# A change to a kernel

A Trainium2 kernel in raw Bass. Each change is traced through the code before it is run; then its result is given, and at the end why.

## The inputs

From the reference program:

~~~python
D_MODEL = 1024
BATCH = 1
SEQ = 512
DEPTH = 1
MIX_WIDTH = D_MODEL
ATT_WIDTH = MIX_WIDTH // 2
RWKV_WIDTH = MIX_WIDTH - ATT_WIDTH
HD_ATT = 64
H_ATT = ATT_WIDTH // HD_ATT
HD_RWKV = 64
H_RWKV = RWKV_WIDTH // HD_RWKV
Q_LORA = 256
KV_LATENT = 128
IDX_HEADS = 8
IDX_DIM = 64
TOPK_MAX = 256
Q_BLOCK = 128
NUM_BUCKETS = 32
MAX_DISTANCE = 128
DECAY_LORA = 64
AAA_LORA = 64
GATE_LORA = 160
GN_EPS = 64e-5
ATT_COLS = Q_LORA + KV_LATENT + IDX_DIM + IDX_HEADS
RWKV_COLS = 3 * RWKV_WIDTH + DECAY_LORA + AAA_LORA + GATE_LORA
IN_COLS = ATT_COLS + RWKV_COLS
D_FF = -(-8 * D_MODEL // 768) * 256
NORM_EPS = 1e-6
DEPTH_2 = 2
CHUNK = 64
RMS_EPS = 1e-6
D_FF_2 = 2816
POOL_WINDOWS = (2, 4, 8, 16)
POOL_GROUP = D_MODEL // 8
POOL_WIDTH = POOL_GROUP * len(POOL_WINDOWS)
FOX_HEADS = 8
FOX_HEAD_DIM = D_MODEL // (2 * FOX_HEADS)
FOX_WIDTH = FOX_HEADS * FOX_HEAD_DIM
AB_IN = POOL_WIDTH + 3 * FOX_WIDTH + FOX_HEADS
AB_MIX = POOL_WIDTH + FOX_WIDTH
MLA_HEADS = 16
MLA_V = 64
def setup_inputs(seed=0):
    out = dict(first_inputs(seed))
    for name, value in second_inputs(seed + 1).items():
        if name != "x":
            out[name + "_2"] = value
    return out
def setup_inputs(seed=0):
    import zlib
    import numpy as np
    out = dict(_drawn_inputs(seed))
    spreads = {}
    factors = {'mix_post_norm': 2.98,
     'ffn_post_norm': 3.696,
     'q_norm': 4.289,
     'kv_norm': 4.446,
     'idx_k_norm': 4.831,
     'w_decay_up': 8.0,
     'a0': 3.581,
     'k_k': 8.0,
     'k_a': 3.007,
     'ln_x_gain': 4.314,
     'ln_x_bias': 8.0,
     'mla_q_norm_2': 8.0,
     'mla_kv_norm_2': 8.0}
    for name, (base, spread) in spreads.items():
        noise = np.random.default_rng([zlib.crc32(name.encode()), seed]).standard_normal(out[name].shape)
        drawn = base * np.exp(spread * noise) if base else spread * noise
        out[name] = __import__('jax').numpy.asarray(drawn.astype(out[name].dtype))
    for name, factor in factors.items():
        out[name] = (out[name] * factor).astype(out[name].dtype)
    return out
~~~

## The kernel

This version passes the check below. Parts that the changes do not touch are left out, as marked.

~~~python
import math
from collections import namedtuple
from contextlib import ExitStack
import numpy as np
import concourse.bass as bass
from concourse import mybir
F32 = mybir.dt.float32
F32R = mybir.dt.float32r
I32 = mybir.dt.int32
ALU = mybir.AluOpType
ACT = mybir.ActivationFunctionType
AX = mybir.AxisListType
P = 128
T = 512
D = 1024
KD = D // P
F = 2816
KF = F // P
HD = 64
TB = T // P
C = 64
# ... lines 22 to 29 left out
WC = 256
# ... lines 31 to 39 left out
ROWS_A = (("ada_b", 48), ("mix_pre_norm", 8), ("c", 8), ("mix_post_norm", 8), ("ffn_pre_norm", 8), ("ffn_post_norm", 8),
          ("q_norm", 2), ("kv_norm", 1), ("w0", 4), ("a0", 4), ("k_k", 4), ("k_a", 4), ("r_k", 4),
          ("ln_x_gain", 4), ("ln_x_bias", 4))
ROWS_B = (("norm_ffn_2", 32), ("norm_mix_2", 16), ("norm_final_2", 8), ("mla_q_norm_2", 2), ("mla_kv_norm_2", 1),
# ... lines 44 to 46 left out
    at, out = base, {}
# ... lines 48 to 51 left out
COL, _end = columns(ROWS_A, 0)
_colb, PAR_W = columns(ROWS_B, P)
COL.update(_colb)
FIRST_ROWS = 3
N_A, N_B, N_1 = (sum(n for _, n in rows) for rows in (ROWS_A, ROWS_B, ROWS_A[:FIRST_ROWS]))
# ... lines 57 to 63 left out
class Plan:
    def __init__(self):
        self.segments, self.order, self.n, self.mark, self.splits = {}, [], 0, 0, 0
    def add(self, name, count, src, marks=2, split=True, frees=None, halves=False):
# ... lines 68 to 74 left out
    def place(self):
        halves = [(r // 2 - 2 * RING, r, None) for r in range(2 * RING)]
        self.slots, self.before, self.parts, self.count, self.half = [], [], [], [], []
        loaded = [0] * 2 * RING
        for s in self.order:
            for c in range(s["count"]):
# ... lines 81 to 83 left out
                half = bool(s["halves"])
# ... lines 85 to 110 left out
class Core:
    def __init__(self, nc, ctx, io, plan):
        self.nc, self.ctx, self.io, self.plan = nc, ctx, io, plan
        sb = lambda name, shape, dt=F32: ctx.enter_context(nc.sbuf_tensor(name, shape, dt))
        sem = lambda name: ctx.enter_context(nc.semaphore(name))
        self.const = sb("const", [P, CONST_W])
        self.par = sb("par", [P, PAR_W])
        self.mod = sb("mod", [P, 48])
        self.coef = sb("coef", [P, 64])
        self.x_squares, self.post_inv, self.next_inv, self.last_pair = (self.coef[:, a:b] for a, b in ((56, 60), (40, 44), (44, 48), (48, 50)))
        self.x = sb("x", [P, KD, T])
        self.h = sb("h", [P, KD, T])
        self.warm = sb("warm", [P, 1])
# ... lines 124 to 126 left out
        self.banks = ctx.enter_context(nc.psum_tensor("bank", [P, 8, 512], F32))
        self.bank = [self.banks[:, i, :] for i in range(8)]
        self.loaded = [sem(f"chunk_loaded{i}") for i in range(2 * RING)]
        self.tiles_done, self.high_done, self.low_done = sem("tiles_done"), sem("high_done"), sem("low_done")
# ... lines 131 to 136 left out
    def k(self, name):
        a, b = CONST[name]
        return self.const[:, a:b]
    def p(self, name, i=0):
        return self.par[:, COL[name] + i:COL[name] + i + 1]
    def keep_clock(self, pe, bank, n):
        for _ in range(n):
            pe.matmul(bank[:, 0:P], self.k("ident"), self.k("ident"), start=True, stop=True)
    def stream(self, sp, upto):
        for n in range(self.issued, min(upto, self.plan.n)):
            for old in self.plan.before[n]:
                o = self.plan.at(old)
                if o["frees"]:
                    sp.wait_ge(*self.released[old])
                elif o["split"]:
                    sp.wait_ge(self.low_done, o["split0"] + old - o["n0"] + 1)
                else:
                    sp.wait_ge(self.tiles_done, self.plan.used(old))
            self.load(sp, n)
        self.issued = max(self.issued, min(upto, self.plan.n))
    def raw(self, n):
        r = self.plan.slots[n]
        return self.ring[:, r // 2, r % 2 * SLOT // 2:SLOT if not self.plan.half[n] else (r % 2 + 1) * SLOT // 2]
    def wait_loaded(self, e, n):
        e.wait_ge(self.loaded[self.plan.slots[n]], self.plan.count[n])
    def load(self, sp, n):
        at = 0
# ... lines 164 to 169 left out
class SumOfSquares:
    def __init__(self, K, st, tag, src, dst, bank):
        self.K, self.src, self.dst, self.bank = K, src, dst, bank
        self.s_sq, self.s_add, self.s_sum = st.sems(f"{tag}_squared", f"{tag}_added", f"{tag}_summed")
    def square(self, k):
        self.K.nc.scalar.activation(self.dst[k], self.src[k], ACT.Square).then_inc(self.s_sq, 1)
# ... lines 176 to 185 left out
        K, d = self.K, self.dst
# ... lines 187 to 194 left out
        K = self.K
        K.nc.scalar.activation(K.warm[:, :], K.k("eps")[:, 0:1], ACT.Sqrt)
class Rstd:
    def __init__(self, K, st, tag, bank, out, width, sums=None):
        self.K, self.bank, self.out, self.width, self.sums = K, bank, out, width, sums
        self.col = st.sb(f"{tag}_root", [P, TB])
        self.value = K.bank[out][:, :]
        self.s_root, self.s_inv, self.s_out = st.sems(f"{tag}_root", f"{tag}_inverse", f"{tag}_spread")
    def root(self, act):
        K = self.K
        if self.sums:
            act.wait_ge(self.sums.s_sum, 1)
        K.nc.scalar.activation(self.col[:, :], K.bank[self.bank][:, 0:TB], ACT.Sqrt, bias=K.k("eps")[:, 0:1],
                               scale=1.0 / self.width).then_inc(self.s_root, 1)
# ... lines 209 to 212 left out
        K = self.K
# ... lines 214 to 222 left out
    def __init__(self, K, st, gain, exact=False):
        self.K, self.gain, self.exact = K, gain, exact
        self.s_sq, self.s_hh, self.s_lo, self.s_acc = st.sems("next_squared", "next_high", "next_low", "next_squares_added")
    def scalar(self, k):
        K = self.K
# ... lines 228 to 232 left out
        K = self.K
# ... lines 234 to 238 left out
        K = self.K
# ... lines 240 to 246 left out
class PostNorm:
    def __init__(self, K, st, coef, acc, sq):
        self.K, self.coef, self.acc, self.sq, self.col = K, coef, acc, sq, st.sb("post_col", [P, TB])
        self.s_sq, self.s_sum, self.s_root, self.s_inv, self.s_spread, self.s_x = st.sems(
            "post_squared", "post_summed", "post_root", "post_inverse", "post_spread", "x")
    def squares(self, act, prev):
        K = self.K
# ... lines 254 to 258 left out
        K = self.K
# ... lines 260 to 274 left out
    def root(self, act):
        K = self.K
# ... lines 277 to 281 left out
    def scale(self, dve, k):
        K = self.K
# ... lines 284 to 288 left out
        K = self.K
        K.nc.vector.tensor_tensor(K.x[:, k, :], K.bank[4 + 2 * (k % 2)][:, :], K.x[:, k, :], ALU.add).then_inc(self.s_x, 1)
class MixSums:
    def __init__(self, K, st, coef, room):
        self.K, self.coef = K, coef
        self.acc, self.sq, self.scaled, self.cross = room[0:3], room[3:5], room[5:7], room[7:9]
        self.s_h, self.s_sq, self.s_cross, self.s_acc, self.s_pair, self.s_own, self.s_sum, self.s_root = st.sems(
            "h", "squared", "crossed", "added", "pair", "own_sums", "sums", "root")
    def scalar(self, n, bank):
        K, act = self.K, self.K.nc.scalar
# ... lines 299 to 307 left out
        K = self.K
# ... lines 309 to 314 left out
        K, c = self.K, self.coef(KD - 1)
# ... lines 316 to 330 left out
        K, last, ones = self.K, (KD - 1) % 2, self.K.k("ones")
# ... lines 332 to 347 left out
    def root(self, act):
        K = self.K
# ... lines 350 to 354 left out
class MixNorm:
    def __init__(self, K, st, coef, gain, shift):
        self.K, self.coef, self.gain, self.shift = K, coef, gain, shift
        self.s_u, self.s_root, self.s_inv, self.s_post, self.s_norm, self.s_h = st.sems(
            "new_squares", "root", "inverse", "post_spread", "norm_spread", "normed")
    def spread(self, pe):
        K = self.K
        for col, bank, s, first in ((K.post_inv, 5, self.s_post, None), (K.next_inv, 7, self.s_norm, self.s_inv)):
# ... lines 363 to 368 left out
        K, v = self.K, self.K.nc.vector
# ... lines 370 to 379 left out
    def root(self, act):
        K = self.K
        act.wait_ge(self.s_u, 1)
        K.nc.scalar.activation(K.next_inv, K.next_inv, ACT.Sqrt, bias=K.k("eps")[:, 0:1], scale=1.0 / D).then_inc(self.s_root, 1)
# ... lines 384 to 387 left out
        K, v = self.K, self.K.nc.vector
# ... lines 389 to 403 left out
    def __init__(self, K, sec, st, first, defer=None, post=None, source=None, mix=None, given=None):
        self.K, self.nc, self.defer, self.source = K, K.nc, defer, source
# ... lines 406 to 426 left out
        self.s_hh, self.s_hl, self.s_hl2 = st.sems("feat_high", "feat_low_even", "feat_low_odd")
    def high(self, act, name, r, words=SLOT):
        K, s = self.K, self.K.plan.segments[name]
# ... lines 430 to 441 left out
        K, s = self.K, self.K.plan.segments[name]
# ... lines 443 to 455 left out
        K, c = self.K, self.nc.scalar.copy
# ... lines 457 to 471 left out
        K = self.K
# ... lines 473 to 480 left out
        K = self.K
# ... lines 482 to 493 left out
        K, source, c = self.K, self.source, self.nc.scalar.copy
# ... lines 495 to 498 left out
        for at, k in enumerate(source.order):
# ... lines 500 to 505 left out
        K, source, v = self.K, self.source, self.nc.vector
        n = self.pieces
        source.make(dve, source.order[0])
        for at, k in enumerate(source.order):
# ... lines 510 to 525 left out
        K, s = self.K, self.K.plan.segments[name]
# ... lines 527 to 540 left out
        K = self.K
# ... lines 542 to 556 left out
        K, v = self.K, self.nc.vector
# ... lines 558 to 582 left out
        K = self.K
# ... lines 584 to 586 left out
        K = self.K
# ... lines 588 to 591 left out
        K = self.K
# ... lines 593 to 602 left out
        K = self.K
# ... lines 604 to 612 left out
    def feature(self, pe, k, wait, cols=slice(0, T)):
# ... lines 614 to 631 left out
    last, n = None, 0
# ... lines 633 to 640 left out
        last = pe.matmul(out, al, bh, start=False, stop=stop and cur is None)
# ... lines 642 to 663 left out
        last = pe.matmul(out, a, b, start=start and n == 0, stop=stop and n == len(pairs) - 1)
    return last
def stage(K, name):
# ... lines 667 to 678 left out
    st.sb = lambda n, shape, dt=F32: st.enter_context(nc.sbuf_tensor(f"{name}_{n}", shape, dt))
# ... lines 680 to 682 left out
    def __init__(self, K, name, hidden=False):
        self.K, self.st, self.parts, self.act = K, stage(K, name), [], None
# ... lines 685 to 742 left out
class Modulation:
    def __init__(self, K, st, name, first, at=0, count=None, rows=(6, 7), turned=5):
        self.K, self.nc, self.name, self.first = K, K.nc, name, first
        self.seg = K.plan.segments[name]
        self.at, self.count, self.rows, self.turned = at, count or self.seg["count"], rows, turned
        self.row = st.sb("row", [P, 2, WC])
        self.zero = st.sb("mod_zero", [P, WC])
        self.s_silu, self.s_row, self.s_turned, self.s_clear = st.sems("silu_c", "row_out", "row_turned", "mod_cleared")
    def begin(self, pe):
        K = self.K
# ... lines 753 to 755 left out
        if self.first == 0:
            pe.wait_ge(self.s_silu, 1)
    def turn(self, pe, r):
        K = self.K
        pe.wait_ge(self.s_row, r - self.at + 1)
        for m in range(2):
            at = self.first + 2 * r + m
            last = pe.matmul(K.bank[self.turned][:, at:at + 1], self.row[:, r % 2, m * P:(m + 1) * P], K.k("ones")[:, 0:1], start=True, stop=True)
        last.then_inc(self.s_turned, 1)
    def chunk(self, pe, r):
        K = self.K
# ... lines 767 to 769 left out
        for half in range(2):
# ... lines 771 to 774 left out
        last.then_inc(K.tiles_done, 1)
# ... lines 776 to 784 left out
    def silu(self):
        K = self.K
        self.nc.scalar.activation(K.coef[:, 0:8], K.par[:, COL["c"]:COL["c"] + 8], ACT.Silu).then_inc(self.s_silu, 1)
    def clear(self):
        self.nc.vector.memset(self.zero[:, :], 0.0).then_inc(self.s_clear, 1)
    def row_out(self, act, r):
        K = self.K
        act.wait_ge(K.tiles_done, self.seg["mark0"] + r + 1)
        self.nc.scalar.activation(self.row[:, r % 2, :], K.bank[self.rows[r % 2]][:, 0:WC], ACT.Copy).then_inc(self.s_row, 1)
    def vector(self, dve):
        K, v, mod, coef = self.K, self.nc.vector, self.K.mod, self.K.coef
        par = lambda name: K.par[:, COL[name]:COL[name] + KD]
# ... lines 797 to 802 left out
class ModulationSums:
    BANK = 6
    def __init__(self, K, st, R, name, first, at, count):
        self.K, self.R, self.nc, self.first = K, R, K.nc, first
        self.seg = K.plan.segments[name]
        self.at, self.count = at, count
        self.row = st.sb("mod_rows", [P, WC])
        self.s_clear, self.s_row, self.s_turned = st.sems("mod_cleared", "mod_row", "mod_turned")
    def clear(self, dve):
        K, R, v = self.K, self.R, self.nc.vector
# ... lines 813 to 817 left out
            v.tensor_tensor(R.sel[:, :], K.k("ident")[:, 0:n], K.k("ident")[:, 32:32 + n], ALU.add)
            for g in (2, 3):
                dve.drain()
                v.tensor_tensor(R.sel[:, :], R.sel[:, :], K.k("ident")[:, 32 * g:32 * g + n], ALU.add)
        v.memset(K.bank[self.BANK][:, 0:WC], 0.0)
        dve.drain()
        v.memset(self.row[:, 0:1], 0.0).then_inc(self.s_clear, 1)
    def chunk(self, pe, r):
        K, n, last_r = self.K, self.seg["n0"] + self.at + r, self.count - 1
# ... lines 827 to 830 left out
        for half in range(2):
            for g in range(4):
                k = 4 * half + g
                last = pe.matmul(K.bank[self.BANK][32 * g:32 * g + self.count, 0:WC], self.R.pad[:, k, last_r - r:last_r - r + self.count],
                                 w[:, k, :], start=r == half == 0, stop=r == last_r and half == 1)
        last.then_inc(K.tiles_done, 1)
    def row_out(self, act):
        act.wait_ge(self.K.tiles_done, self.seg["mark0"] + self.at + self.count)
        self.nc.scalar.copy(self.row[:, :], self.K.bank[self.BANK][:, 0:WC]).then_inc(self.s_row, 1)
    def turn(self, pe):
        pe.wait_ge(self.s_row, 1)
        for m in range(2):
            at = WC + m * self.count
            last = pe.matmul(self.K.bank[self.BANK][:, at:at + self.count], self.row[:, m * P:(m + 1) * P], self.R.sel[:, :], start=True, stop=True)
        last.then_inc(self.s_turned, 1)
    def vector(self, dve):
        K, n = self.K, self.count
# ... lines 848 to 850 left out
        turned = K.bank[self.BANK][:, WC:WC + 2 * n].rearrange("p (m r) -> p r m", r=n)
        return self.nc.vector.tensor_tensor(v(K.mod[:, a:a + 2 * n]), turned, v(K.par[:, a:a + 2 * n]), ALU.add)
    def factors(self):
        K, v, mod, coef = self.K, self.nc.vector, self.K.mod, self.K.coef
        par = lambda name: K.par[:, COL[name]:COL[name] + KD]
        v.tensor_tensor(coef[:, 16:24], mod[:, 16:24], par("mix_post_norm"), ALU.mult)
        v.scalar_tensor_tensor(coef[:, 24:32], mod[:, 32:40], 1.0, par("ffn_pre_norm"), ALU.add, ALU.mult)
        v.tensor_tensor(coef[:, 32:40], mod[:, 40:48], par("ffn_post_norm"), ALU.mult)
class FirstPart:
    GROUPS = KD // 2
    def __init__(self, K, sec, follows, M, sq, wuq, room):
        self.K, self.nc, self.M, self.sq = K, K.nc, M, sq
        st = sec.part("first")
        self.seg = K.plan.segments["mod1"]
        self.split = Split(K, sec, st, follows)
        self.hh, self.hl = self.split.hh, self.split.hl
        self.rows, self.root, self.row = st.sb("rows", [P, 2, P]), st.sb("root", [P, TB]), (M.wa, M.g)
        rkv = M.rkv[:, :, :].rearrange("p a b -> p (a b)")
        self.xin = rkv[:, 0:TB * D].rearrange("p (t n) -> p t n", n=D)
        words = 2 * O_R
        flat = (rkv[:, 8 * T:8 * T + words], rkv[:, 8 * T + D:8 * T + D + words], wuq[:, :, :].rearrange("p a b -> p (a b)")[:, 0:words],
                room[:, 0:2, :].rearrange("p a b -> p (a b)")[:, 0:words])
        self.raw, self.iwt = flat, room[:, :, :].rearrange("p a b -> p (a b)")[0:8, 3 * T + KD * 72:4 * T + KD * 72]
        self.wh, self.wl = ([w[:, 1, j * D:j * D + words] for j in range(2)] for w in (sec.wh, sec.wl))
        self.s_x, self.s_w = [st.sem(f"x_in{t}") for t in range(TB)], [st.sem(f"latent_weights_in{j}") for j in range(self.GROUPS)]
        (self.s_ident, self.s_zero, self.s_rows1, self.s_rows2, self.s_turn1, self.s_turn2, self.s_par, self.s_clear, self.s_silu, self.s_root, self.s_inv,
         self.s_spread) = st.sems("ident", "rows_zero", "first_rows", "late_rows", "first_rows_turned", "late_rows_turned", "par", "mod_cleared", "silu_c",
                                  "root", "inverse", "spread")
        (self.s_xt, self.s_xv, self.s_xa, self.s_row, self.s_turned, self.s_h, self.s_hh, self.s_lo, self.s_wh, self.s_wl, self.s_done, self.s_latent,
         self.s_latent_sq) = st.sems("x_turned", "x_vector", "x_scalar", "mod_row", "mod_turned", "feature", "feature_high", "feature_low", "latent_high",
                                     "latent_low", "rows_multiplied", "latents_out", "latents_squared")
        self.first = None
        sec.add(self)
    def rows_in(self, e, which, group, at, sem):
        n = 0
        for name, cnt in group:
            for dst, src in param_rows(self.K.io, name, cnt, self.rows, which, at):
                e.dma_start(dst, src).then_inc(sem, 16)
                n += 1
            at += cnt
        return n
    def weights_in(self, sp, j):
        w_in = self.K.io["w_in"][0].rearrange("(k p) n -> p k n", p=P)
        sp.dma_start(self.raw[j].rearrange("p (k n) -> p k n", n=O_R), w_in[:, 2 * j:2 * j + 2, 0:O_R]).then_inc(self.s_w[j], 16)
    def sync(self, sp):
        K, io, early = self.K, self.K.io, CONST["freq"][1]
        sp.dma_start(K.const[:, 0:early], io["const"][:, 0:early]).then_inc(self.s_ident, 16)
        K.stream(sp, 2)
# ... lines 899 to 933 stand in the diff
                at = 8 * (m // 2) + 2 * j + m % 2
                last = pe.matmul(K.bank[5][:, at:at + 1], self.row[j % 2][:, m * P:(m + 1) * P], K.k("ones")[:, 0:1], start=True, stop=True)
            last.then_inc(self.s_turned, 1)
        def late_rows():
# ... lines 938 to 944 stand in the diff
            wh, wl = (w[k // 2 % 2].rearrange("p (k n) -> p k n", n=O_R)[:, k % 2, :] for w in (self.wh, self.wl))
            xh, xl = self.hh[:, k, :], self.hl[:, k, :]
# ... lines 947 to 952 stand in the diff
        pe.wait_ge(self.s_zero, 1)
        pe.transpose(K.bank[5][:, 0:N_1], self.rows[0:N_1, 0, :], K.k("ident")[0:N_1, 0:N_1]).then_inc(self.s_turn1, 1)
# ... lines 955 to 989 stand in the diff
            act.wait_ge(self.s_x[t], 16)
            a.activation(K.h[:, 2 * t:2 * t + 2, :].rearrange("p a b -> p (a b)"), self.xin[:, t, :], ACT.Square, accum_out=K.x_squares[:, t:t + 1])
        def row_out(j):
            act.wait_ge(K.tiles_done, self.seg["mark0"] + 2 * j + 2)
# ... lines 994 to 1019 stand in the diff
        self.split.high(act, *self.follow)
        for n, latent in enumerate((self.M.cq[:, 0, :], self.M.cq[:, 1, :], self.M.ckv[:, :], self.M.ik[:, :])):
            act.wait_ge(self.s_latent, n + 1)
# ... lines 1023 to 1034 stand in the diff
            pair = lambda x: x[:, 0:16].rearrange("p (a k) -> p a k", a=2)[:, :, 2 * j:2 * j + 2]
            v.tensor_tensor(pair(mod), pair(K.bank[5]), pair(K.par), ALU.add)
            dve.drain()
            at = COL["mix_pre_norm"] + 2 * j
            v.scalar_tensor_tensor(coef[:, 8 + 2 * j:10 + 2 * j], mod[:, 8 + 2 * j:10 + 2 * j], 1.0, K.par[:, at:at + 2], ALU.add, ALU.mult)
            dve.drain()
        def feature(k):
            v.tensor_scalar(K.h[:, k, :], K.h[:, k, :], coef[:, 8 + k:9 + k], mod[:, k:k + 1], ALU.mult, ALU.add).then_inc(self.s_h, 1)
        def low(k):
            dve.wait_ge(self.s_hh, k + 1)
            v.tensor_tensor(self.hl[:, k, :], K.h[:, k, :], self.hh[:, k, :].bitcast(F32), ALU.subtract).then_inc(self.s_lo, 1)
        def weights_low(j):
            dve.wait_ge(self.s_wh, j + 1)
            v.tensor_tensor(self.wl[j % 2], self.raw[j], self.wh[j % 2].bitcast(F32), ALU.subtract).then_inc(self.s_wl, 1)
        v.memset(self.rows[:, :, :], 0.0).then_inc(self.s_zero, 1)
        for b in (6, 7):
# ... lines 1051 to 1079 stand in the diff
            v.tensor_copy(latent, K.bank[n][:, :]).then_inc(self.s_latent, 1)
        for half in (slice(0, 64), slice(64, P)):
            v.tensor_copy(M.ik[half, :], K.bank[3][0:64, :])
        v.tensor_copy(self.iwt, K.bank[3][64:72, :])
        dve.drain().then_inc(self.s_latent, 1)
    def gpsimd(self, pool):
        pass
THIRDS = (4, 4, 3)
LAG = 3
def ffn_chunk(g, u, d, c):
    t, r = divmod(c, 12)
    ups = 2 * THIRDS[t]
    if r < ups:
        return (g, u)[r % 2][:, :, (r // 2) * WC + 4 * WC * t:(r // 2 + 1) * WC + 4 * WC * t]
    return d[:, 8 * t:8 * t + ups, (r - ups) * WC:(r - ups + 1) * WC]
def ffn_part(K, sec, name, residual, defer=None, ahead=None, exact=False, post=None, sums=None, mix=None):
    nc, plan = K.nc, K.plan
    st = sec.part(name)
    S = Split(K, sec, st, name, defer, post, mix=mix)
    ah, al, g, a = sec.act
    s_raw, s_gate, s_silu, s_act, s_al, s_free, s_sq, s_acc = st.sems("gate_out", "gate_scaled", "silu", "act", "act_low", "out_read", "out_squared", "squares_added")
# ... lines 1101 to 1105 left out
    def sync(sp):
        K.stream(sp, plan.end(name) + RING)
    def tensor(pe):
        two = lambda w, l, k: [(w[:, k, m * P:(m + 1) * P], l[:, k, m * P:(m + 1) * P]) for m in range(2)]
        def first_chunks():
            K.keep_clock(pe, K.bank[0], 10 if mix else 8)
            gate, up = S.chunk(pe, name, 0, WC), None
            for n in range(KD + LAG):
                if mix and n in (2, 3):
                    K.keep_clock(pe, K.bank[2], 7 if n == 2 else 3)
                if n < KD:
                    for last in product3_row(pe, [K.bank[0][:, :], K.bank[1][:, :]], two(*gate, n), S.feature(pe, n, True), n):
                        last.then_inc(K.tiles_done, 1)
                if n >= LAG:
# ... lines 1120 to 1123 left out
                    for last in product3_row(pe, [K.bank[2][:, :], K.bank[3][:, :]], two(*up, k), S.feature(pe, k, False), k):
                        last.then_inc(K.tiles_done, 1)
# ... lines 1126 to 1128 left out
        for t, c0, i0, steps in thirds:
            for p in range(steps):
                for which in range(2):
# ... lines 1132 to 1137 left out
                    elif i >= 2:
                        pe.wait_ge(s_act if which else s_gate if defer else s_silu, i)
                    for last_m in product3_two(pe, [K.bank[2 * which + m][:, :] for m in range(2)],
                                               [(two(wh, wl, k), lambda k=k: S.feature(pe, k, c == 0)) for k in range(KD)]):
                        last_m.then_inc(K.tiles_done, 1)
# ... lines 1143 to 1147 left out
            for d in range(4):
# ... lines 1149 to 1151 left out
                for last_m in product3_two(pe, [K.bank[4 + 2 * (d % 2) + m][:, :] for m in range(2)],
                                           [(two(wh, wl, f), lambda f=f: hidden(f, d == 0)) for f in range(nf)]):
                    last_m.then_inc(K.tiles_done, 1)
    def scalar(act):
# ... lines 1156 to 1162 left out
        for t, c0, i0, steps in thirds:
            for r in range(2 * steps + 4):
                c = c0 + r
                if c == 0:
                    for m in range(2 if post else 0):
                        act.wait_ge(K.tiles_done, plan.tile(name, c, m))
# ... lines 1169 to 1176 left out
                if r < 2 * steps and r % 2 == 0:
                    for m in range(2):
                        i = i0 + r + m
                        if defer:
                            act.wait_ge(s_gate, i + 1)
                            nc.scalar.activation(g[:, m, :], g[:, m, :], ACT.Silu).then_inc(s_silu, 1)
                        else:
                            act.wait_ge(K.tiles_done, plan.tile(name, c, m))
                            if i >= 2:
                                act.wait_ge(s_act, i - 1)
                            nc.scalar.activation(g[:, m, :], K.bank[m][:, :], ACT.Silu).then_inc(s_silu, 1)
# ... lines 1188 to 1199 left out
    def vector(dve):
# ... lines 1201 to 1205 left out
        for t, c0, i0, steps in thirds:
            for r in range(2 * steps + 4):
# ... lines 1208 to 1216 left out
                if r >= 2 * steps:
# ... lines 1218 to 1221 left out
                    for m in range(2):
                        to = (K.x if residual else K.h)[:, 2 * d + m, :]
                        bank = K.bank[4 + 2 * (d % 2) + m][:, :]
                        dve.wait_ge(K.tiles_done, plan.tile(name, c, m))
# ... lines 1226 to 1430 left out
def finish_part(K, sec, gain):
# ... lines 1432 to 1434 left out
    s_h, s_sq, s_sum, s_root, s_inv, s_t, s_cv, s_ca, s_d = st.sems(
# ... lines 1436 to 1470 left out
    def tensor(pe):
        def turn(n, ks):
            half, t = pieces[n]
            for k in ks:
                last = pe.transpose(K.bank[4 * half + t][:, (k % 4) * P:(k % 4) * P + P], h[k][:, t * P:(t + 1) * P], K.k("ident"))
            return last
# ... lines 1477 to 1505 left out
def in_proj_stage(K, M, room, wuq, wiq):
# ... lines 1507 to 1631 left out
    def helper(e, t, bank):
        seg, j, m, _, _, shape, _, _ = tiles[t]
# ... lines 1634 to 1638 left out
        nc.scalar.activation(box["part"][0:shape[0], t % 2, 1:T + 1], bank[0:shape[0], :], ACT.Copy,
                             scale=K.p("mu_rkv", mus[t])[0:shape[0], :]).then_inc(box["part_done"], 1)
# ... lines 1641 to 1667 left out
def dsa_front_stage(K, A, M, y):
    nc, io = K.nc, K.io
    with stage(K, "front") as st:
# ... lines 1671 to 1677 left out
        wg, wg2, root = st.sb("wg", [P, 512]), st.sb("wg2", [32, 512]), st.sb("root", [P, 4, 8])
# ... lines 1679 to 1681 left out
        s_gate_in, s_rk, s_mean, s_centred, s_sum, s_bonus, s_sq, s_var, s_root, s_inv, s_spread, s_done = st.sems(
# ... lines 1683 to 1717 left out
        with nc.Block() as block:
# ... lines 1719 to 1810 left out
            def _(act):
# ... lines 1812 to 1816 left out
                def square(p):
                    act.wait_ge(s_centred, p + 1)
                    nc.scalar.activation(sq[:, p, :], y[:, 4 + p, :], ACT.Square).then_inc(s_sq, 1)
# ... lines 1820 to 1830 left out
                nc.scalar.activation(root[:, :, :].rearrange("p a b -> p (a b)"), K.banks.rearrange("p b n -> p (b n)")[:, 0:1024:32], ACT.Sqrt, bias=K.k("eps")[:, 1:2],
                                     scale=1.0 / HD).then_inc(s_root, 1)
# ... lines 1833 to 2029 left out
def mixer1(K, coef):
    nc = K.nc
    with ExitStack() as st:
        sb = lambda n, shape: st.enter_context(nc.sbuf_tensor(n, shape, F32))
# ... lines 2034 to 2157 left out
def turn_blocks(K, pe, bank, x):
    for c in range(NCH):
        cols = slice(c * C, (c + 1) * C)
# ... lines 2161 to 2163 left out
def products_of_round():
    order = ["T0", "T1", "TT0.1", "TT1.1", "NR0", "NR1", "X0.1", "X1.1"]
    behind = {1: ("at0",), 2: ("at1",), 3: (), 4: ("KK0",), 5: ("kht1", "KK1")}
    turned = {1: (), 2: ("bht0",), 3: ("bht1",), 4: ("kht0",)}
# ... lines 2168 to 2183 left out
def rwkv_round_stage(K, M, A, R, rnd, y, loads):
# ... lines 2185 to 2188 left out
    with stage(K, f"rwkv{rnd}") as st:
        root, oka = st.sb("root", [P, 2, 8]), st.sb("oka", [P, 2])
        S = st.sb("state", [P, 2, 2, HD])
        s_lora, s_sig, s_kk, s_sq, s_norm, s_root, s_inv, s_spread, s_scan, s_exp, s_grow, s_ready, s_late, s_v, s_vt = st.sems(
# ... lines 2193 to 2196 left out
        mod = ModulationSums(K, st, R, "mod3", 16, 8 * rnd, 8)
# ... lines 2198 to 2567 left out
def rwkv(K, M, A, y, loads):
    nc = K.nc
    with ExitStack() as st:
        sb = lambda n, shape: st.enter_context(nc.sbuf_tensor(n, shape, F32))
        R = Bag()
# ... lines 2573 to 2709 left out
def mixer2(K, gain):
    nc = K.nc
    with ExitStack() as st:
        sb = lambda n, shape: st.enter_context(nc.sbuf_tensor(n, shape, F32))
# ... lines 2714 to 2724 left out
        attention_stage(K, "fox", 8, HD, lambda h, i: B.q[r(h), h // 2, i * P:(i + 1) * P], lambda h, w: B.k[r(h), h // 2, 0:w],
                        lambda h, s: B.v[:, s, h * 64:(h + 1) * 64], 64, lambda h, i: y[:, 4 + h // 2, i * P:(i + 1) * P],
                        bias=lambda h, i: B.mask[:, 384 - i * P:384 - i * P + (i + 1) * P],
                        decay=lambda h, i, w: (B.fq[d(h), h // 2, i * P:(i + 1) * P], B.fk[d(h), 0:w]))
ROPE = 32
QK = 96
# ... lines 2731 to 2739 left out
GROUPS = (4, 4, 4, 4, 6)
# ... lines 2741 to 2891 left out
class Dense:
# ... lines 2893 to 2900 left out
    def operand(self, name, k):
# ... lines 2902 to 2905 left out
        row, half = {"b11": (k, 0), "b21": (4 + k, 0), "b22": (4 + k, 1)}[name]
# ... lines 2907 to 2913 left out
class NextOperands:
# ... lines 2915 to 2923 left out
    def square(self, n):
        K, k = self.K, n // 2 + 4 * (n % 2)
        if n >= 3:
            self.nc.scalar.wait_ge(self.s_acc, n - 2)
        self.nc.scalar.activation(K.h[:, 0 if n == 0 else 1 + n % 2, :], K.x[:, k, :], ACT.Square).then_inc(self.s_sq, 1)
# ... lines 2929 to 3041 left out
    def root(self, act):
# ... lines 3043 to 3058 left out
def out_blocks(K, sec, name, gain):
    nc, plan, B = K.nc, K.plan, sec.blocks
    st = sec.part(name)
    seg = plan.segments[name]
# ... lines 3063 to 3065 left out
    s_hh, s_hl, s_free = st.sems("source_high", "source_low", "added")
    nxt = NextOperands(K, st, sec, gain)
    steps = {4: 0, 5: 1, 8: 2, 9: 3, 10: 4, 12: 5, 14: 6}
    hh, hl = ([x[:, k, :] for k in range(KD)] for x in (sec.act_hi, sec.act_lo))
# ... lines 3070 to 3118 left out
class PostOperands(NextOperands):
# ... lines 3120 to 3127 left out
    def post_scalar(self, act, B):
# ... lines 3129 to 3131 left out
        for i in range(self.ITEMS):
            B.high(act, i)
            if i == 3:
                act.wait_ge(self.s_post_sum, 1)
                self.nc.scalar.activation(self.post_col[:, :], K.bank[4][:, 0:T:P], ACT.Sqrt, bias=K.k("eps")[:, 0:1],
                                          scale=1.0 / D).then_inc(self.s_post_root, 1)
# ... lines 3138 to 3236 left out
def ffn_blocks(K, sec, name, ahead, operands=False, exact=False, plain_tiles=PLAIN):
# ... lines 3238 to 3243 left out
    s_b, s_c, s_e1, s_u2, s_e3, s_e4, s_gate, s_silu, s_e5, s_act, s_ah, s_al, s_free = st.sems(
# ... lines 3245 to 3447 left out
def mla_in_blocks(K, sec, R, gain):
# ... lines 3449 to 3461 left out
    wr, pos_i, ang, turn = narrow(R.ckv[:, :]), R.kr[:, :].bitcast(I32), R.cos[:, :], R.sin[:, :]
# ... lines 3463 to 3676 left out
def mla_tensors(K, ctx):
    sb = lambda n, shape: ctx.enter_context(K.nc.sbuf_tensor(n, shape, F32))
# ... lines 3679 to 3843 left out
~~~

## The check

Each version is built for the chip and then run in the instruction-level simulator with its race detector on. The run must end, and the outputs must be finite and agree with the reference within bounds. A version can fail by a data race, a semaphore race, a deadlock, NaN or inf, wrong values, a read of memory that it has not written, or a refusal by the build. The simulator fills memory that was never written with NaN and refuses most reads of bytes that still belong to an earlier tile.

## Change 1, to the kernel above

~~~diff
--- before.py
+++ after.py
@@ -899,35 +899,34 @@
         for t in range(TB):
             sp.dma_start(self.xin[:, t, :], io["x"][0, t * P:(t + 1) * P, :]).then_inc(self.s_x[t], 16)
         self.weights_in(sp, 0)
-        K.stream(sp, 4)
-        self.weights_in(sp, 1)
-        sp.wait_ge(self.s_zero, 1)
-        self.n_late = self.rows_in(sp, 0, ROWS_A[FIRST_ROWS:], N_1, self.s_rows2) + self.rows_in(sp, 1, ROWS_B, 0, self.s_rows2)
-        K.stream(sp, 6)
-        self.weights_in(sp, 2)
-        K.stream(sp, 8)
-        self.weights_in(sp, 3)
+        for j in range(1, self.GROUPS):
+            K.stream(sp, 2 * j + 1)
+            self.weights_in(sp, j)
+            K.stream(sp, 2 * j + 2)
+            if j == 2:
+                sp.wait_ge(self.s_zero, 1)
+                self.n_late = len(ROWS_A[FIRST_ROWS:]) + self.rows_in(sp, 1, ROWS_B, 0, self.s_rows2)
         sp.dma_start(K.const[:, early:CONST_W], io["const"][:, early:CONST_W]).then_inc(K.const_in, 16)
     def tensor(self, pe):
         K = self.K
         def turn_x(k, t):
-            return pe.transpose(K.bank[k % 4][:, t * P:(t + 1) * P], self.xin[:, t, k * P:(k + 1) * P], K.k("ident"))
+            at = k // 4 * 2 * P + t % 2 * P
+            return pe.transpose(K.bank[k % 4][:, at:at + P], self.xin[:, t, k * P:(k + 1) * P], K.k("ident"))
         def spread():
             pe.wait_ge(self.s_inv, 1)
             for b in range(TB):
                 last = pe.matmul(K.bank[4][:, b * P:(b + 1) * P], self.root[:, b:b + 1].broadcast_to([P, P]), K.k("ident"), start=True, stop=True)
             last.then_inc(self.s_spread, 1)
-        def modulation(j):
-            for c in range(2):
-                n = self.seg["n0"] + 2 * j + c
-                K.wait_loaded(pe, n)
-                w = K.raw(n).rearrange("p (k n) -> p k n", n=WC)
-                for half in range(2):
-                    for g in range(4):
-                        k = 4 * half + g
-                        last = pe.matmul(K.bank[6 + j % 2][32 * g:32 * g + 1, c * WC:(c + 1) * WC], K.coef[:, k:k + 1], w[:, k, :],
-                                         start=half == 0, stop=half == 1)
-                last.then_inc(K.tiles_done, 1)
+        def modulation(j, c):
+            n = self.seg["n0"] + 2 * j + c
+            K.wait_loaded(pe, n)
+            w = K.raw(n).rearrange("p (k n) -> p k n", n=WC)
+            for half in range(2):
+                for g in range(4):
+                    k = 4 * half + g
+                    last = pe.matmul(K.bank[6 + j % 2][32 * g:32 * g + 1, c * WC:(c + 1) * WC], K.coef[:, k:k + 1], w[:, k, :],
+                                     start=half == 0, stop=half == 1)
+            last.then_inc(K.tiles_done, 1)
         def turn(j):
             pe.wait_ge(self.s_row, j + 1)
             for m in range(4):
@@ -938,7 +937,7 @@
             pe.wait_ge(self.s_rows2, 16 * self.n_late)
             pe.transpose(K.bank[4][:, P:P + N_A], self.rows[0:N_A, 0, :], K.k("ident")[0:N_A, 0:N_A])
             pe.transpose(K.bank[4][:, 2 * P:2 * P + N_B], self.rows[0:N_B, 1, :], K.k("ident")[0:N_B, 0:N_B]).then_inc(self.s_turn2, 1)
-        def row(k):
+        def row(k, turned=None):
             if k % 2 == 0:
                 pe.wait_ge(self.s_wl, k // 2 + 1)
             pe.wait_ge(self.s_lo, k + 1)
@@ -947,6 +946,8 @@
             for p, (w, x) in enumerate(((wh, xh), (wh, xl), (wl, xh))):
                 for m, (a, n) in enumerate(LATENT):
                     last = pe.matmul(K.bank[m][0:n, :], w[:, a:a + n], x, start=k == 0 and p == 0, stop=k == KD - 1 and p == 2)
+                if p == 1 and turned:
+                    turn(turned)
             last.then_inc(self.s_done, 1)
         pe.wait_ge(self.s_ident, 16)
         pe.wait_ge(self.s_rows1, 16 * FIRST_ROWS)
@@ -955,35 +956,42 @@
         pe.wait_ge(self.s_par, 1)
         pe.wait_ge(self.s_clear, 2)
         pe.wait_ge(self.s_silu, 1)
-        modulation(0)
-        for t in range(TB):
-            pe.wait_ge(self.s_x[t], 16)
-            for k in range(4):
-                last = turn_x(k, t)
-                if t == TB - 1:
-                    last.then_inc(self.s_xt, 1)
-            if t == 0:
+        modulation(0, 0)
+        modulation(0, 1)
+        for half in range(2):
+            for t in range(2):
+                pe.wait_ge(self.s_x[2 * half + t], 16)
+                for b in range(4):
+                    if half and t == 0:
+                        pe.wait_ge(self.s_xv, b + 1)
+                    turn_x(b, 2 * half + t)
+                    last = turn_x(b + 4, 2 * half + t)
+                    if t == 1:
+                        last.then_inc(self.s_xt, 1)
+            if half == 0:
                 turn(0)
-        for k in range(4, KD):
-            pe.wait_ge(self.s_xv, k - 3)
-            for t in range(TB):
-                last = turn_x(k, t)
-            last.then_inc(self.s_xt, 1)
+        K.keep_clock(pe, K.bank[4], 4)
         spread()
-        pe.wait_ge(self.s_xv, KD - 2)
+        modulation(1, 0)
+        pe.wait_ge(self.s_xv, 6)
         pe.wait_ge(self.s_xa, 2)
-        K.keep_clock(pe, K.bank[3], 8)
-        for j in range(self.GROUPS):
-            row(2 * j)
-            if j == 0:
-                modulation(1)
-            if j + 1 < self.GROUPS:
-                turn(j + 1)
-            row(2 * j + 1)
-            if j == 1:
-                late_rows()
-            if j + 2 < self.GROUPS:
-                modulation(j + 2)
+        row(0)
+        modulation(1, 1)
+        row(1, 1)
+        modulation(2, 0)
+        row(2)
+        modulation(2, 1)
+        row(3, 2)
+        modulation(3, 0)
+        row(4)
+        modulation(3, 1)
+        late_rows()
+        row(5, 3)
+        row(6)
+        row(7)
+    def halves_out(self, b, half):
+        K, cols = self.K, slice(half * 2 * P, (half + 1) * 2 * P)
+        return K.x[:, b:b + 5:4, cols], K.bank[b][:, :].rearrange("p (a n) -> p a n", a=2)
     def scalar(self, act):
         K, a = self.K, self.nc.scalar
         def square(t):
@@ -994,26 +1002,36 @@
             if j >= 2:
                 act.wait_ge(self.s_turned, j - 1)
             a.copy(self.row[j % 2][:, :], K.bank[6 + j % 2][:, :]).then_inc(self.s_row, 1)
-        act.wait_ge(self.s_zero, 1)
-        self.rows_in(act, 0, ROWS_A[:FIRST_ROWS], 0, self.s_rows1)
-        act.wait_ge(self.s_par, 1)
-        a.activation(K.coef[:, 0:8], K.par[:, COL["c"]:COL["c"] + 8], ACT.Silu).then_inc(self.s_silu, 1)
-        a.activation(K.warm[:, :], K.k("eps")[:, 0:1], ACT.Sqrt)
-        row_out(0)
-        for t in range(TB):
-            square(t)
-        act.drain()
-        a.activation(self.root[:, :], K.x_squares, ACT.Sqrt, bias=K.k("eps")[:, 0:1], scale=1.0 / D).then_inc(self.s_root, 1)
-        for k in (4, 5):
-            act.wait_ge(self.s_xt, k + 1)
-            a.copy(K.x[:, k, :], K.bank[k % 4][:, :]).then_inc(self.s_xa, 1)
-        for j in range(self.GROUPS):
-            if j:
-                row_out(j)
+        def x_out(b):
+            act.wait_ge(self.s_xt, 4 + b + 1)
+            a.copy(*self.halves_out(b, 1)).then_inc(self.s_xa, 1)
+        def weights_high(j):
             act.wait_ge(self.s_w[j], 16)
             if j >= 2:
                 act.wait_ge(self.s_done, 2 * j - 2)
             a.copy(self.wh[j % 2], self.raw[j]).then_inc(self.s_wh, 1)
+        act.wait_ge(self.s_zero, 1)
+        self.rows_in(act, 0, ROWS_A[:FIRST_ROWS], 0, self.s_rows1)
+        self.rows_in(act, 0, ROWS_A[FIRST_ROWS:], N_1, self.s_rows2)
+        act.wait_ge(self.s_par, 1)
+        a.activation(K.coef[:, 0:8], K.par[:, COL["c"]:COL["c"] + 8], ACT.Silu).then_inc(self.s_silu, 1)
+        a.activation(K.warm[:, :], K.k("eps")[:, 0:1], ACT.Sqrt)
+        square(0)
+        square(1)
+        row_out(0)
+        square(2)
+        square(3)
+        act.drain()
+        a.activation(self.root[:, :], K.x_squares, ACT.Sqrt, bias=K.k("eps")[:, 0:1], scale=1.0 / D).then_inc(self.s_root, 1)
+        x_out(2)
+        weights_high(0)
+        x_out(3)
+        for k in (0, 1):
+            act.wait_ge(self.s_h, k + 1)
+            a.activation(self.hh[:, k, :], K.h[:, k, :], ACT.Identity, bias=K.mod[:, k:k + 1]).then_inc(self.s_hh, 1)
+        for j in range(1, self.GROUPS):
+            weights_high(j)
+            row_out(j)
             for k in (2 * j, 2 * j + 1):
                 act.wait_ge(self.s_h, k + 1)
                 a.copy(self.hh[:, k, :], K.h[:, k, :]).then_inc(self.s_hh, 1)
@@ -1023,12 +1041,10 @@
             a.activation(self.sq[n], latent, ACT.Square).then_inc(self.s_latent_sq, 1)
     def vector(self, dve):
         K, v, M, mod, coef = self.K, self.nc.vector, self.M, self.K.mod, self.K.coef
-        def x_out(k):
-            dve.wait_ge(self.s_xt, k + 1)
-            v.tensor_copy(K.x[:, k, :], K.bank[k % 4][:, :]).then_inc(self.s_xv, 1)
+        def x_out(b, half):
+            dve.wait_ge(self.s_xt, 4 * half + b + 1)
+            v.tensor_copy(*self.halves_out(b, half)).then_inc(self.s_xv, 1)
         def normed(k):
-            if k in (4, 5):
-                dve.wait_ge(self.s_xa, k - 3)
             v.tensor_tensor(K.h[:, k, :], K.x[:, k, :], K.bank[4][:, :], ALU.mult)
         def modulation(j):
             dve.wait_ge(self.s_turned, j + 1)
@@ -1051,29 +1067,35 @@
             v.memset(K.bank[b][:, :], 0.0).then_inc(self.s_clear, 1)
         dve.wait_ge(self.s_turn1, 1)
         v.tensor_copy(K.par[:, 0:N_1], K.bank[5][:, 0:N_1]).then_inc(self.s_par, 1)
-        for k in range(4):
-            x_out(k)
+        for b in range(4):
+            x_out(b, 0)
+        modulation(0)
+        x_out(0, 1)
         dve.wait_ge(self.s_root, 1)
         v.reciprocal(self.root[:, :], self.root[:, :]).then_inc(self.s_inv, 1)
-        for k in (6, 7):
-            x_out(k)
+        x_out(1, 1)
+        weights_low(0)
+        dve.drain()
         dve.wait_ge(self.s_spread, 1)
-        for k in range(2):
+        for k in (0, 1):
+            v.scalar_tensor_tensor(K.h[:, k, :], K.x[:, k, :], coef[:, 8 + k:9 + k], K.bank[4][:, :], ALU.mult, ALU.mult).then_inc(self.s_h, 1)
+        for k in (0, 1):
+            dve.wait_ge(self.s_hh, k + 1)
+            v.scalar_tensor_tensor(self.hl[:, k, :], K.h[:, k, :], mod[:, k:k + 1], self.hh[:, k, :].bitcast(F32), ALU.add,
+                                   ALU.subtract).then_inc(self.s_lo, 1)
+        dve.wait_ge(self.s_xa, 2)
+        for k in range(2, KD):
             normed(k)
-        for j in range(self.GROUPS):
+        for j in range(1, self.GROUPS):
+            weights_low(j)
             modulation(j)
             feature(2 * j)
             feature(2 * j + 1)
-            weights_low(j)
             low(2 * j)
             low(2 * j + 1)
-            if j == 0:
-                for k in range(2, KD):
-                    normed(k)
-            if j == 2:
-                dve.wait_ge(self.s_turn2, 1)
-                v.tensor_copy(K.par[:, N_1:N_A], K.bank[4][:, P + N_1:P + N_A])
-                v.tensor_copy(K.par[:, P:P + N_B], K.bank[4][:, 2 * P:2 * P + N_B])
+        dve.wait_ge(self.s_turn2, 1)
+        v.tensor_copy(K.par[:, N_1:N_A], K.bank[4][:, P + N_1:P + N_A])
+        v.tensor_copy(K.par[:, P:P + N_B], K.bank[4][:, 2 * P:2 * P + N_B])
         self.split.low(dve, *self.follow)
         dve.wait_ge(self.s_done, KD)
         for n, latent in enumerate((M.cq[:, 0, :], M.cq[:, 1, :], M.ckv[:, :])):
~~~

### Trace

Step 1. The hunks in order.
- `sync`: latent-weight loads interleave with `K.stream`, and `s_zero` plus the ROWS_B loads move into trip j=2. `n_late` becomes `len(ROWS_A[FIRST_ROWS:])` plus the ROWS_B count.
- `turn_x`: a new column `at` in banks 0-3. `modulation(j, c)` handles one chunk (banks 6, 7).
- `row(k, turned)`: issues `turn` (bank 5) between products p=1 and p=2.
- PE body: x is turned in two token halves, `keep_clock` moves to bank 4, and the modulation chunks and turns are reordered around the rows. `halves_out` is new.
- ACT: late ROWS_A DMAs, `x_out(2)`, `x_out(3)`, `weights_high`, and Identity with bias for k=0,1.
- DVE: `x_out(b, half)`, fused features 0 and 1, the remaining norms, and the par copy after the loop.

Step 2. Do the bank columns match `halves_out`? For k=1, t=0,1 the columns are 0 and 128; for k=5 they are 256 and 384. Bank 1 in half 0 is therefore [x1 tokens 0-255, x5 tokens 0-255]. The view `"p (a n) -> p a n", a=2` gives [P,2,256], and `K.x[:, 1:6:4, 0:256]` selects k=1 and 5. For b=3, `3:8:4` gives 3 and 7. Half 1 repeats with t%2 and columns 256-511. Shapes and data agree.

Step 3. Can PE overwrite a bank before it is read, or collide on it? `s_xt` rises at t==1: 1..4 in half 0 and 5..8 in half 1. DVE `x_out(b,0)` waits for b+1, the last write of bank b in that half. PE in half 1 waits `s_xv, b+1` before the first write of bank b. `x_out(0,1)` waits 5, `x_out(1,1)` waits 6, and ACT waits 7 and 8. Each reader has its bank to itself. `row(0)` starts in banks 0-3 after `s_xv` 6 and `s_xa` 2, which are all the half-1 readers. Closed.

Step 4. Start-up order. PE: both chunks of modulation 0, half 0, `turn(0)` (needs `s_row` 1). ACT: squares 0 and 1, `row_out(0)`, squares 2 and 3, `s_root`. DVE: four half-0 copies, `modulation(0)` (needs `s_turned` 1), `x_out(0,1)`, the reciprocal, `x_out(1,1)`, `weights_low(0)` (needs `s_wh` 1, which ACT gives after `x_out(2)` at `s_xt` 7). In half 1 PE needs from DVE only `s_xv` up to 4 to reach `s_xt` 8, and DVE gives that before `modulation(0)`. There is no cycle. `spread` needs `s_inv`, which is given before `weights_low(0)`.

Step 5. Are the fused features right and ordered? Each is x·coef·bank4, ACT makes hh = h + mod, and hl = (h + mod) − hh. That is the old value without storing the shift in `K.h[:, 0:2]`. Operands: one PSUM tensor (bank 4), one SBUF tensor and a [P,1] scalar, within the one-PSUM-input rule of the Trainium skill's PSUM page. The second form has two SBUF inputs, both full-partition. `K.x[:,0]` and `K.x[:,1]` come wholly from DVE, and `dve.drain()` stands between. The VectorE page of the Trainium skill warns that queue order does not make a same-engine read after write safe. `mod` and `coef` are drained inside `modulation`. ACT reads `mod` after `s_h`. DVE rereads `K.h` after `s_hh`, which follows `s_h`. The square dumps into `K.h` finish before `s_root`, hence before `s_spread`. Whether any unseen line reads `K.h[:, 0:2]` afterwards is left out; the printed consumers use hh and hl.

Step 6. Norms 2..7: `x[2]` half 0 is DVE's and half 1 is ACT's; `s_xa` 2 is waited. `x[4]` and `x[5]` half 1 are DVE's and drained. The in-place `feature` follows `modulation(1)`, which drains. Sound.

Step 7. The loop. j=1: ACT `weights_high(1)`, then `row_out(1)` needing both chunks of modulation 1; PE issues (1,0) before `row(0)` and (1,1) after it. `row(1,1)` needs `s_lo` 2, already given by the fused pair, and its `turn(1)` needs `s_row` 2. DVE `modulation(1)` needs `s_turned` 2. It runs.
j=2: `weights_high(2)` needs `s_done` 2 (rows 0 and 1). Chunk (2,1) follows `row(2)`, which needs `s_lo` 3 and `s_wl` 2 from j=1. `turn(2)` in `row(3)` needs `s_row` 3. It runs.
j=3: `s_done` 4; chunk (3,1) follows `row(4)`, which needs `s_lo` 5 from j=2; `turn(3)` in `row(5)` needs `s_row` 4. It runs, and rows 6 and 7 follow.

Step 8. Reuse in the loop. Chunk (2,0) rewrites bank 6 after `turn(1)` saw `s_row` 2, so `row_out(0)` has finished reading. Bank 7 at (3,0) follows `turn(2)` at `s_row` 3. Bank 5: `turn(2)` comes after `s_lo` 4, and `modulation(1)` precedes `low(2)`. `row[j % 2]` is guarded by `s_turned, j - 1`. wl[0] is rewritten at j=2 after `s_wh` 3, itself after `s_done` 2. The `turn` inside a row writes bank 5 alone, so its start flag does not clear bits of banks 0-3. Inside bank 6 or 7, chunk c=1 starts only after the c=0 groups are complete. Clean.

Step 9. Late rows. ACT adds 12 names and SP adds ROWS_B, and PE waits for the whole sum, so two queues on one semaphore are harmless if each ROWS_A name is one DMA. `param_rows` is left out; the three first names give one each, by `16 * FIRST_ROWS`. ACT's loads follow `s_zero` and touch partitions from N_1=64 up, disjoint from the first transpose.

Step 10. Bank 4. `keep_clock` and `spread` are both PE, before any reader. `late_rows` overwrites columns 128 up after `row(4)` saw `s_lo` 5, past all norms. The par copy now ends the DVE loop, so `row(7)` (`s_lo` 8) no longer covers it. Can the next PE work hit bank 4 during that copy? `self.split.low(dve, *self.follow)` comes after the copy in DVE's queue, and the following chunk's low weights depend on it. The following part's PE lines are left out, so this is not fully closed. ACT readers of late par pass `s_latent`, which follows the copy.

Step 11. Stream: `weights_in(1)` is issued after chunk 2 and `weights_in(3)` after chunk 6. Even with a four-chunk ring, chunk 6 would wait for (1,0), which PE issues before any row. The order of `tiles_done` marks is unchanged. No cycle shows.

Step 12. No printed line fails. The riskiest new access is the late bank 4 read, ordered ahead of `split.low`; the DMA count per ROWS_A name comes second. The forecast is a pass, with a data race as the main alternative.

Verdict before the run: it passes the check (chance of passing: 79 in 100).

### Result

The version passed the check. It also gave the right result on a Trainium2 chip.

## Why change 1 passed

A near version failed with a data race:

~~~text
PsumBankConflict: PSUM bank conflict (core 0): PE WRITE(bank) and the earlier DVE READ(bank) both use PSUM bank 5, partitions 0-31, and nothing orders them: the earlier instruction is DVE instruction #9 and engine PE is only synchronized with DVE instructions through #8.
Prior Instruction I-995 : DVE TensorTensor wait:S[first_mod_turned]>=1 out=[dt.float32@mod_set:[[48, 128], [8, 2], [1, 2]]] in=[dt.float32@bank_set+2560:[[4096, 128], [8, 2], [1, 2]], dt.float32@par_set:[[208, 128], [8, 2], [1, 2]]] op=AluOpType.add 
[cut]
~~~

From that version to this one:

~~~diff
--- before.py
+++ after.py
@@ -971,5 +971,5 @@
             if half == 0:
                 turn(0)
-        K.keep_clock(pe, K.bank[5][:, P:T], 4)
+        K.keep_clock(pe, K.bank[4], 4)
         spread()
         modulation(1, 0)
@@ -1076,4 +1076,5 @@
         x_out(1, 1)
         weights_low(0)
+        dve.drain()
         dve.wait_ge(self.s_spread, 1)
         for k in (0, 1):
~~~

The easiest place to break is the PE warm-up put straight after the two x halves: `K.keep_clock(pe, K.bank[4], 4)`. At that point PE's last wait on DVE is `pe.wait_ge(self.s_xv, b + 1)` with b = 3, so DVE is known done only through its four half-0 copies.

Counting DVE: three memsets, the `K.par` copy and four `x_out(b, 0)` make instructions 1 to 8. Number 9 is the add of `modulation(0)`, which reads `K.bank[5]`. The near version warmed up on `K.bank[5][:, P:T]`, and the message names that pair: a PE write against DVE instruction #9, PE synchronized only through #8. Using columns from P up does not help: the PSUM page has two engines collide on one bank and quadrant even at disjoint columns.

Bank 4 has no earlier printed reader in this part. Its next writer, `spread()`, is on PE too, and DVE reads it only after `dve.wait_ge(self.s_spread, 1)`. PE's next write to bank 5 is `turn(1)` inside `row(1, 1)`, behind `pe.wait_ge(self.s_lo, k + 1)` at 2; DVE raises that after #9. By that page the near version could collide on the chip too, if the two accesses overlap in time (not run). The other differing line, `dve.drain()`, stands after #9 and raises no semaphore, so it orders nothing for PE and plays no part in this message.

The trace in hindsight. The forecast was right. Step 10 decided it: "`keep_clock` and `spread` are both PE, before any reader" is the fact that clears the conflict the message names. Step 7 supplies the other half, `s_lo` 2 before `turn(1)`, though no step says outright that `modulation(0)` is still unordered with PE at the warm-up. Steps 9, 10 and 11 leaned on left-out lines (`param_rows`, the following part's PE work, the ring). The simulator pass settles the late-row count and the late bank 4 copy for the checker; the chip run gave a right result but does not prove an order."}

To carry over. When clock-keeping matmuls are moved or given another PSUM bank, count how far PE's waits reach into each other engine's queue, and check that every read or write of that whole bank there lies within that reach or stands behind a wait for a PE increment that covers those matmuls (one on the last of them, on a later matmul or on a drain after them); disjoint columns do not help.
